# A change to a kernel

A Trainium2 kernel in Tile. Each change is traced through the code before it is run; then its result is given, and at the end why.

## The inputs

From the reference program:

~~~python
D_MODEL = 1024
BATCH = 1
SEQ = 512
DEPTH = 2
CHUNK = 64
Q_BLOCK = 128
EPS = 1e-6
ML_HEADS = 4
ML_HD = 256
ML_W = ML_HEADS * ML_HD
ML_CONV = 4
GLA_HEADS = 4
GLA_DK = 64
GLA_DV = 128
GLA_WK = GLA_HEADS * GLA_DK
GLA_W = GLA_HEADS * GLA_DV
GLA_RANK = 16
GLA_TAU = 16.0
DSA_HEADS = 4
DSA_HD = 128
DSA_W = DSA_HEADS * DSA_HD
IDX_HEADS = 8
IDX_DIM = 64
TOPK_MAX = 256
REL_BUCKETS = 32
REL_MAX_DIST = 128
D_MIX = ML_W + GLA_W + DSA_W
COLUMN_LAYOUT = (
    ('ml_q', ML_W), ('ml_k', ML_W), ('ml_v', ML_W), ('ml_o', ML_W), ('ml_z', ML_W),
    ('ml_i', ML_HEADS), ('ml_f', ML_HEADS),
    ('gla_q', GLA_WK), ('gla_k', GLA_WK), ('gla_v', GLA_W), ('gla_a', GLA_RANK), ('gla_r', GLA_W),
    ('dsa_q', DSA_W), ('dsa_k', DSA_W), ('dsa_v', DSA_W), ('dsa_z', DSA_W),
    ('idx_q', IDX_HEADS * IDX_DIM), ('idx_k', IDX_DIM), ('idx_w', IDX_HEADS),
)
N_IN = sum(width for _, width in COLUMN_LAYOUT)
kernel_name = 'hybrid_mlstm_gla_dsa_block'
def setup_inputs(seed: int = 0) -> dict:
    key = jax.random.key(seed)
    ks = jax.random.split(key, 16)
    f32 = jnp.float32
    def nrm(k, shape, scale):
        return jax.random.normal(k, shape, f32) * scale
    x = nrm(ks[0], (BATCH, SEQ, D_MODEL), 1.0)
    norm_g = 1.0 + nrm(ks[1], (DEPTH, D_MODEL), 0.02)
    w_in = nrm(ks[2], (DEPTH, D_MODEL, N_IN), D_MODEL ** -0.5)
    ml_conv_w = nrm(ks[3], (DEPTH, ML_CONV, 2 * ML_W), ML_CONV ** -0.5)
    ml_conv_b = nrm(ks[4], (DEPTH, 2 * ML_W), 0.02)
    ml_b_i = nrm(ks[5], (DEPTH, ML_HEADS), 0.1)
    ml_b_f = jnp.linspace(3.0, 6.0, ML_HEADS, dtype=f32)[None, :] + nrm(ks[6], (DEPTH, ML_HEADS), 0.1)
    ml_norm_g = 1.0 + nrm(ks[7], (DEPTH, ML_W), 0.02)
    gla_w_a = nrm(ks[8], (DEPTH, GLA_RANK, GLA_WK), GLA_RANK ** -0.5)
    gla_b_a = nrm(ks[9], (DEPTH, GLA_WK), 0.02)
    gla_norm_g = 1.0 + nrm(ks[10], (DEPTH, GLA_W), 0.02)
    dsa_q_g = 1.0 + nrm(ks[11], (DEPTH, DSA_HD), 0.02)
    dsa_k_g = 1.0 + nrm(ks[12], (DEPTH, DSA_HD), 0.02)
    w_out = nrm(ks[13], (DEPTH, D_MIX, D_MODEL), D_MIX ** -0.5)
    rel_bias = nrm(ks[14], (REL_BUCKETS, DSA_HEADS), 0.2)
    return {'x': x, 'norm_g': norm_g, 'w_in': w_in, 'ml_conv_w': ml_conv_w, 'ml_conv_b': ml_conv_b,
            'ml_b_i': ml_b_i, 'ml_b_f': ml_b_f, 'ml_norm_g': ml_norm_g, 'gla_w_a': gla_w_a,
            'gla_b_a': gla_b_a, 'gla_norm_g': gla_norm_g, 'dsa_q_g': dsa_q_g, 'dsa_k_g': dsa_k_g,
            'w_out': w_out, 'rel_bias': rel_bias}
def setup_inputs(seed=0):
    import zlib
    import numpy as np
    out = dict(_drawn_inputs(seed))
    spreads = {}
    factors = {'ml_conv_b': 7.647,
     'ml_b_i': 64.0,
     'ml_norm_g': 4.67,
     'gla_b_a': 8.0,
     'gla_norm_g': 7.009,
     'dsa_q_g': 8.0,
     'dsa_k_g': 8.0,
     'rel_bias': 19.316}
    for name, (base, spread) in spreads.items():
        noise = np.random.default_rng([zlib.crc32(name.encode()), seed]).standard_normal(out[name].shape)
        drawn = base * np.exp(spread * noise) if base else spread * noise
        out[name] = jnp.asarray(drawn.astype(out[name].dtype))
    for name, factor in factors.items():
        out[name] = (out[name] * factor).astype(out[name].dtype)
    return out
~~~

## The kernel

This version passes the check below. Parts that the changes do not touch are left out, as marked.

~~~python
import math
from contextlib import ExitStack
import numpy as np
import concourse.bass as bass
import concourse.tile as tile
from concourse import mybir
from concourse._compat import with_exitstack
F32 = mybir.dt.float32
F32R = mybir.dt.float32r
U8 = mybir.dt.uint8
BF16 = mybir.dt.bfloat16
AF = mybir.ActivationFunctionType
OP = mybir.AluOpType
AX = mybir.AxisListType
PSUM = bass.MemoryType.PSUM
DRAM = bass.MemoryType.DRAM
S = 512
D = 1024
DEPTH = 2
NB = S // 128
KT = D // 128
EPS = 1e-6
N_IN = 9312
BUCKETS = 32
OFF = dict(ml_q=0, ml_k=1024, ml_v=2048, ml_o=3072, ml_z=4096, ml_i=5120, ml_f=5124,
# ... lines 26 to 28 left out
LEVELS = (64, 32, 16, 8, 4, 2, 1)
AHEAD_LEVELS = 3
RELW = 640
NEG_INADM = -3.0e38
NEG_TAKEN = -3.3e38
NEG_CUT = -3.2e38
NEG_MASK = -1.0e30
def shape_constants():
    ident = np.eye(128, dtype=np.float32)
    s = np.arange(128)[:, None]
    l = np.arange(128)[None, :]
    lev = np.zeros((128, len(LEVELS), 128), np.float32)
    for i, h in enumerate(LEVELS):
        lev[:, i, :] = (s // (2 * h) == l // (2 * h)) & (s % (2 * h) < h) & (l % (2 * h) >= h)
    rel = np.arange(RELW) - 512
    n = np.abs(rel)
# ... lines 45 to 50 left out
    onehot = (bucket[None, :] == np.arange(BUCKETS)[:, None]).astype(np.float32)
    return {"c_ident": ident, "c_lev": lev, "c_onehot": onehot}
HALVES = (slice(0, 64), slice(64, 128))
MISC = (("idx_k", 64, 0), ("gla_a", 16, 64), ("ml_i", 4, 96), ("ml_f", 4, 100), ("idx_w", 8, 104))
def group_order():
    order = []
    def cols(name, g=0):
        order.append(("in", OFF[name] + 256 * g))
    def out(q):
        order.append(("out", 512 * q, 0))
        order.append(("out", 512 * q, 512))
    def unit(kind, g):
        if kind == "dsa":
            for n in ("dsa_q", "dsa_k", "dsa_v"):
                cols(n, g)
        else:
            for n in ML_ORDER:
                cols(n, g)
    def steps(plan):
        for step in plan:
            if step[0] == "close":
                for g in range(2):
                    cols(step[1], step[2] + g)
                out(step[3])
            else:
                unit(*step)
    cols("gla_v", 0)
# ... lines 78 to 85 left out
ML_ORDER = ("ml_o", "ml_q", "ml_k", "ml_v")
PLAN = (("ml", 0), ("ml", 1), ("ml", 2), ("close", "ml_z", 0, 0), ("ml", 3), ("close", "gla_r", 0, 2), ("dsa", 0), ("dsa", 1), ("close", "ml_z", 2, 1), ("close", "dsa_z", 0, 3))
def pack_weights(w_in, w_out):
    order = group_order()
    pack = np.zeros((DEPTH, len(order), 128, 2048), w_in.dtype)
    for layer in range(DEPTH):
        for i, spec in enumerate(order):
            dst = pack[layer, i]
            if spec[0] == "in":
                w = w_in[layer, :, spec[1]:spec[1] + 256]
                dst.reshape(128, KT, 256)[:] = w.reshape(KT, 128, 256).transpose(1, 0, 2)
            elif spec[0] == "gqk":
                d = dst.reshape(128, KT, 2, 128)
                for b, name in enumerate(("gla_q", "gla_k")):
                    w = w_in[layer, :, OFF[name] + 128 * spec[1]:OFF[name] + 128 * spec[1] + 128]
                    d[:, :, b, :] = w.reshape(KT, 128, 128).transpose(1, 0, 2)
            elif spec[0] == "out":
                w = w_out[layer, spec[1]:spec[1] + 512, spec[2]:spec[2] + 512]
                dst.reshape(128, 4, 512)[:] = w.reshape(4, 128, 512).transpose(1, 0, 2)
            else:
                d = dst[:, 0:1024].reshape(128, KT, 128)
                for name, n, at in MISC:
                    w = w_in[layer, :, OFF[name]:OFF[name] + n]
                    d[:, :, at:at + n] = w.reshape(KT, 128, n).transpose(1, 0, 2)
                dst[:, 0:1024] = d.reshape(128, 1024)
    return pack
PAR_W = 108
TICK_PE = 1.3
TICK_K, TICK_T = 4, 2
SEMAPHORE = 0.2
BEHIND = {"sel": ("dve",)}
BACKLOG = {None: 5.0, "sel": 2.0}
ALONE = ("gla", "ml", "sel", "scores")
BUFFERS = {"gla": 7, "dsa": 2, "ml": 4, "mlv": 1, "conv": 2, "qk": 2, "y": 2, "scores": 4, "gates": 5}
PRIORITY = {"conv": 0, "y": 0, "norm": 0, "split": 0, "ml": 1, "mlv": 1, "scores": 1, "gla": 2, "dsa": 2, "sel": 3}
# ... lines 121 to 135 left out
def free_size(ap):
    return math.prod(ap.shape[1:])
class Meter:
    def __init__(self, engine, name, clock):
        self.engine, self.name, self.clock = engine, name, clock
    def __getattr__(self, op):
        f = getattr(self.engine, op)
        def call(*args, **kw):
            self.clock.book(self.name, self.cost(op, args, kw))
            return f(*args, **kw)
        return call
    def cost(self, op, args, kw):
        out = args[0]
        if op == "dma_start":
            return None
        if self.name == "pe":
            if op == "transpose":
                return 0.107
            n, one_pass = free_size(out), kw["rhs"].dtype == F32R
            return max(n, 256) / 2400 if one_pass else max(4 * n, 128) / 2400
        n = free_size(args[1]) if op in ("max", "reduce_sum") else free_size(out)
        return {"act": 0.11 + n / 1250, "dve": 0.07 + n / 960, "pool": 0.1 + n / 560}[self.name]
class Clock:
    DMA = 2.5
    def __init__(self):
        self.at = dict(pe=0.0, act=0.0, dve=0.0, pool=0.0)
        self.now = 0.0
    def begin(self):
        self.now = self.at["pe"]
    def book(self, engine, cost):
        at = self.at
        if cost is None:
            self.now = max(self.now, at["pe"] + self.DMA)
            return
        at[engine] = max(at[engine], at["pe"]) + cost
        self.now = max(self.now, at[engine])
class Background:
    def __init__(self, clock, buffers):
        self.clock, self.buffers = clock, buffers
        self.tasks = []
    def add(self, gen, kind=None, ready=0.0):
        task = {"gen": gen, "done": False, "kind": kind, "started": False, "ready": ready}
        self.tasks.append(task)
        return task
    def startable(self, task):
        if task["started"]:
            return True
        active = [t["kind"] for t in self.tasks if t["started"]]
        if task["kind"] in ALONE and task["kind"] in active:
            return False
        return sum(BUFFERS.get(k, 0) for k in active + [task["kind"]]) <= self.buffers
    def start(self, gen, kind):
        task = self.add(gen, kind)
        while not self.startable(task):
            self.stall()
        self.step(task)
        return task
    def step(self, task):
        task["started"] = True
        self.clock.begin()
        after = None
        try:
            after = next(task["gen"])
        except StopIteration:
            task["done"] = True
            self.tasks.remove(task)
        task["ready"] = self.clock.at[after] if after else self.clock.now + SEMAPHORE
    def due(self, task):
        late = BACKLOG.get(task["kind"], BACKLOG[None])
        return max(task["ready"], max(self.clock.at[e] for e in BEHIND.get(task["kind"], ("act", "dve", "pool"))) - late)
    def pick(self):
        for task in sorted(self.tasks, key=lambda t: PRIORITY.get(t["kind"], 1)):
            if self.startable(task) and self.due(task) <= self.clock.at["pe"]:
                return task
    def tick(self):
        end = self.clock.at["pe"] + TICK_PE
        task = self.pick()
        while task and self.clock.at["pe"] < end:
            self.step(task)
            task = self.pick()
    def drain(self, *tasks):
        while not all(t["done"] for t in tasks):
            self.stall()
    def stall(self):
        task = self.pick()
        if task:
            self.step(task)
        else:
            self.clock.at["pe"] = min(self.due(t) for t in self.tasks if self.startable(t))
@with_exitstack
def hybrid_kernel(ctx, tc, a, out, dbg=None):
    bass_nc = tc.nc
    clock = Clock()
    class nc:
        tensor = Meter(bass_nc.tensor, "pe", clock)
        scalar = Meter(bass_nc.scalar, "act", clock)
        vector = Meter(bass_nc.vector, "dve", clock)
        gpsimd = Meter(bass_nc.gpsimd, "pool", clock)
        sync = bass_nc.sync
    def D_(name, ap):
        if dbg and name in dbg:
            nc.gpsimd.dma_start(dbg[name], ap)
    ctx.enter_context(tc.manual_schedule())
    N_T4, N_T2, N_F8, VA_BUFS = 8, 21, 2, 1
    W_BUFS, LOAD = 5, 4.5
    const = ctx.enter_context(tc.tile_pool(name="const", bufs=1))
    par = ctx.enter_context(tc.tile_pool(name="par", bufs=2))
    wp = ctx.enter_context(tc.tile_pool(name="wp", bufs=2))
    wk = ctx.enter_context(tc.tile_pool(name="wk", bufs=2))
    sm = ctx.enter_context(tc.tile_pool(name="sm", bufs=8))
    dram = ctx.enter_context(tc.tile_pool(name="dram", bufs=2, space=DRAM))
    psp = ctx.enter_context(tc.tile_pool(name="psp", bufs=3, space=PSUM))
    psa = ctx.enter_context(tc.tile_pool(name="psa", bufs=5, space=PSUM))
    def pp(name):
        return psp.tile([128, 512], F32, tag="pp", name=name)
    def pa(name):
        return psa.tile([128, 512], F32, tag="pa", name=name)
    def t4(name, n=1024):
        return wk.tile([128, 1024], F32, tag="t4", name=name, bufs=N_T4)[:, 0:n]
    def t2(name, n=512):
        return wk.tile([128, 516], F32, tag="t2", name=name, bufs=N_T2)[:, 0:n]
    def f8(name):
        return wk.tile([128, 2048], F32R, tag="f8", name=name, bufs=N_F8)
    def small(name, n=8, bufs=None):
        return sm.tile([128, n], F32, tag=f"s{n}", name=name, bufs=bufs or {1: 10, 4: 14, 8: 3}[n])
    def blocks(t, b):
        return t.rearrange("p (b c) -> p b c", b=b)
    xr = const.tile([128, NB, D], F32, name="xr")
    def load_x(sb):
        nc.sync.dma_start(xr[:, sb, :], a["x"][0, 128 * sb:128 * sb + 128, :])
    load_x(0)
    ident = const.tile([128, 128], F32, name="ident")
    nc.scalar.dma_start(ident, a["c_ident"])
    mhalf = const.tile([128, 8], F32, name="mhalf")
    nc.vector.memset(mhalf, -0.5)
    warm = const.tile([128, 8], F32, name="warm")
    nc.scalar.activation(warm, mhalf, AF.Exp)
    sel0 = const.tile([128, 128], BF16, name="sel0")
    nc.gpsimd.memset(sel0, 0.0)
    nc.gpsimd.memset(sel0[0:64, 64:128], NEG_MASK)
    selt = [sel0] + [const.tile([128, 128 * (i + 1)], BF16, name=f"sel{i}") for i in range(1, NB)]
    head = const.tile([128, 2], F32, name="head")
    nc.vector.memset(head, 0.0)
    for odd, r in enumerate(HALVES):
        nc.vector.memset(head[r, odd:odd + 1], 1.0)
    xhi = const.tile([128, KT, S], F32R, name="xhi")
    xlo = const.tile([128, KT, S], F32R, name="xlo")
    lev = const.tile([128, len(LEVELS), 128], U8, name="lev")
    def rstd_of(ss, n, dim, rs, scale=1.0):
        nc.gpsimd.tensor_scalar(rs, ss, scale / dim, scale * EPS, op0=OP.mult, op1=OP.add)
        nc.gpsimd.tensor_tensor(rs, rs, mhalf[:, :n], op=OP.pow)
    def high_part(ps, hi, gain=None):
        if gain is None:
            nc.scalar.activation(hi, ps, AF.Copy)
        else:
            for c in range(ps.shape[1]):
                nc.scalar.activation(hi[:, c], ps[:, c], AF.Copy, scale=gain[:, c:c + 1])
    def low_part(ps, hi, lo, gain=None):
        if gain is None:
            nc.vector.tensor_sub(lo, ps, hi.bitcast(F32))
        else:
            for c in range(ps.shape[1]):
                nc.vector.scalar_tensor_tensor(lo[:, c], ps[:, c], gain[:, c:c + 1], hi[:, c].bitcast(F32),
                                               op0=OP.mult, op1=OP.subtract)
    def split_task(pieces):
        for ps, hi, _ in pieces:
            high_part(ps, hi)
        yield
        for ps, hi, lo in pieces:
            low_part(ps, hi, lo)
    order = [(layer, i) + spec for layer in range(DEPTH) for i, spec in enumerate(group_order())]
    halves_of = [1 if spec[2] == "misc" else 2 for spec in order]
    to_load = [(k, half) for k in range(len(order)) for half in range(halves_of[k])]
    loaded, ready, parts, half_done = {}, {}, [], []
    state = {"held": 0, "split": 0, "used": 0, "done": 0}
    def load(limit):
        while to_load and state["held"] < limit:
            state["held"] += 1
            k, half = to_load.pop(0)
            layer, i = order[k][:2]
            raw = wp.tile([128, 1024], F32, tag="w", name=f"raw{k}_{half}", bufs=W_BUFS)
            nc.sync.dma_start(raw, a["w_pack"][layer, i, :, 1024 * half:1024 * half + 1024])
            loaded[k, half] = (raw, clock.at["pe"] + LOAD)
    def split():
        k = state["split"]
        if k == len(order):
            return
        state["split"] += 1
        ready[k] = [], []
        for half in range(halves_of[k]):
            parts.append((k,) + loaded.pop((k, half)))
    def split_part():
        if half_done:
            k, raw, hi = half_done.pop()
            lo = wp.tile([128, 1024], F32R, tag="w", name=f"lo{k}", bufs=W_BUFS)
# ... lines 331 to 336 left out
        if parts and parts[0][2] <= clock.at["pe"]:
            k, raw, _ = parts.pop(0)
            hi = wp.tile([128, 1024], F32R, tag="hi", name=f"hi{k}", bufs=4)
            nc.scalar.activation(hi, raw, AF.Copy)
            half_done.append((k, raw, hi))
    def finish_split(k):
        while any(p[0] <= k for p in parts + half_done):
            if not half_done:
                clock.at["pe"] = max(clock.at["pe"], parts[0][2])
            split_part()
    def take(kind, at=None):
        k = state["used"]
        assert order[k][2] == kind and (at is None or order[k][3] == at), (order[k], kind, at)
        state["used"] += 1
        finish_split(k)
        return ready.pop(k)
    def done_with_group():
        finish_split(state["split"] - 1)
        state["held"] -= halves_of[state["done"]]
        state["done"] += 1
        load(W_BUFS - 1)
        split()
    bg = Background(clock, N_T2 - 1)
    def tick():
        split_part()
        bg.tick()
    def mm3(ps, lh, ll, rh, rl, first, last):
        nc.tensor.matmul(ps, lhsT=lh, rhs=rh, start=first, stop=False)
        nc.tensor.matmul(ps, lhsT=lh, rhs=rl, start=False, stop=False)
        nc.tensor.matmul(ps, lhsT=ll, rhs=rh, start=False, stop=last)
    def proj_t(w, blk, s0=0):
        wh, wl = w
        ps = pp("pt")
        c = slice(128 * blk, 128 * blk + 128)
        for k in range(KT):
            mm3(ps[:, s0:S], wh[k][:, c], wl[k][:, c], xhi[:, k, s0:S], xlo[:, k, s0:S], k == 0, k == KT - 1)
            if k % TICK_T == TICK_T - 1 and k < KT - 1:
                tick()
        return ps
    def proj_n(w, pair):
        ps = pp("pn")
        for j in range(2):
            proj_n_half(ps, w, pair, j)
            if j == 0:
                tick()
        return ps
    def proj_n_half(ps, w, pair, j):
        wh, wl = w
        s = slice(128 * (2 * pair + j), 128 * (2 * pair + j) + 128)
        o = ps[:, 256 * j:256 * j + 256]
        for k in range(KT):
            mm3(o, xhi[:, k, s], xlo[:, k, s], wh[k], wl[k], k == 0, k == KT - 1)
            if k % TICK_K == TICK_K - 1 and k < KT - 1:
                tick()
    def chunks_n(name, g, f):
        w = take("in", OFF[name] + 256 * g)
        for pr in range(2):
            f(pr, proj_n(w, pr))
            if pr:
                done_with_group()
            tick()
    def chunks_two(name, f, before):
        ws = [take("in", OFF[name])]
        for pr in range(2):
            pss = [pp("pn") for _ in range(2)]
            for j in range(2):
                before(2 * pr + j)
                for g in range(2):
                    if g == len(ws):
                        ws.append(take("in", OFF[name] + 256))
                    proj_n_half(pss[g], ws[g], pr, j)
                    if j:
                        f(g, pr, pss[g])
                    if pr and j:
                        done_with_group()
                    tick()
    def chunks_t(w, f, s0=0):
        for b in range(2):
            f(b, proj_t(w, b, s0))
            if b:
                done_with_group()
            tick()
    def keep_n(name, g):
        t = blocks(t4(name), NB)
        def f(pr, ps):
            nc.scalar.activation(t[:, 2 * pr:2 * pr + 2, :], blocks(ps, 2), AF.Copy)
        chunks_n(name, g, f)
        return t
    def log_sigmoid(dst, z, tmp):
        nc.vector.scalar_tensor_tensor(tmp, z, -1.0, z, op0=OP.mult, op1=OP.min)
        yield
        nc.scalar.activation(tmp, tmp, AF.Exp)
        nc.scalar.activation(tmp, tmp, AF.Ln, bias=1.0)
        nc.scalar.activation(warm, mhalf, AF.Exp)
        yield
        nc.vector.scalar_tensor_tensor(dst, z, 0.0, tmp, op0=OP.min, op1=OP.subtract)
    skew = dram.tile([4, 128 * RELW], F32, name="skew", bufs=1)
    def bias_rows(h, n):
        rows = skew[h, 128:128 + 128 * (RELW - 1)].rearrange("(p r) -> p r", r=RELW - 1)
        return rows[:, 512 - n:512]
    def build_bias():
# ... lines 438 to 445 left out
        for c in range(2):
            n = RELW // 2
            ps = pa("psb")
            nc.tensor.matmul(ps[0:4, 0:n], lhsT=rb[:BUCKETS, 0:4], rhs=oh[:BUCKETS, n * c:n * c + n],
                             start=True, stop=True)
            nc.scalar.activation(tb[:, n * c:n * c + n], ps[0:4, 0:n], AF.Copy)
        flat = dram.tile([4, RELW], F32, name="flat", bufs=1)
        nc.gpsimd.dma_start(flat, tb)
        nc.gpsimd.dma_start(skew.rearrange("h (p r) -> h p r", r=RELW),
                            flat[:, None, :].to_broadcast([4, 128, RELW]))
        yield
    def load_levels():
        levf = t4("levf", 128 * len(LEVELS)).rearrange("p (v l) -> p v l", l=128)
        nc.scalar.dma_start(levf, a["c_lev"])
        nc.gpsimd.tensor_copy(lev, levf)
    def norm_in(gain, sb):
        xs = t4("xs")
# ... lines 463 to 466 left out
        yield
        nc.scalar.activation(xs, xr[:, sb, :], AF.Copy, scale=rs)
        yield
        split = []
        for half in range(2):
            ps = pa("psx")
            for j in range(4):
                k = 4 * half + j
                nc.tensor.transpose(ps[:, 128 * j:128 * j + 128], xs[:, 128 * k:128 * k + 128], ident)
            d = (slice(None), slice(4 * half, 4 * half + 4), slice(128 * sb, 128 * sb + 128))
            split.append((blocks(ps, 4), xhi[d], xlo[d], gain[:, 4 * half:4 * half + 4]))
            high_part(split[-1][0], split[-1][1], split[-1][3])
# ... lines 479 to 482 left out
    def load_parameters(layer):
        pv = par.tile([128, PAR_W], F32, name="pv")
        nc.scalar.dma_start(pv, a["par_pack"][layer])
        return pv
    params = []
    def norm_task(layer, sb, ready=0.0):
        return bg.add(norm_in(params[layer][:, 88:96], sb), "norm", ready)
# ... lines 490 to 502 left out
    for layer in range(DEPTH):
        L = {}
# ... lines 505 to 507 left out
        wa = par.tile([80, 256], F32, name="wa")
        nc.scalar.dma_start(wa[64:80], a["gla_w_a"][layer])
        nc.vector.tensor_scalar(gq[:, 0:1], gq[:, 0:1], 128.0 ** -0.5, None, op0=OP.mult)
        def y_part(yt, hn, ps, c0, pr):
# ... lines 512 to 518 left out
            if rs is None:
                nc.vector.tensor_tensor(d, d, blocks(zz, 2), op=OP.mult)
            else:
                n = 4 * 256 // rs.shape[1]
                for j in range(512 // n):
# ... lines 524 to 529 left out
            if not yt:
                yt.extend(blocks(f8(n), 4) for n in ("yhi", "ylo"))
            pt = pa("psy")
            for c in range(2):
                for j in range(2):
                    nc.tensor.transpose(pt[:, 256 * c + 128 * j:256 * c + 128 * j + 128],
                                        v[:, 2 * pr + j, 128 * c:128 * c + 128], ident)
            d = (slice(None), slice(c0, c0 + 2), slice(256 * pr, 256 * pr + 256))
            high_part(blocks(pt, 2), yt[0][d], gain)
            yield
            low_part(blocks(pt, 2), yt[0][d], yt[1][d], gain)
        def y_group(name, hns, g0=0):
            yt, tasks = [], []
            def part(g, pr, ps):
                tasks.append(bg.start(y_part(yt, hns[g], ps, 2 * g, pr), "y"))
            for g in range(2):
                chunks_n(name, g0 + g, lambda pr, ps: part(g, pr, ps))
            return yt, tasks
        def w_out_part(q, yt, tasks, after=None):
            ws = [take("out", 512 * q)]
            def chunk(sb, half):
                bg.drain(*tasks[sb // 2::2])
                yhi, ylo = yt
                s = slice(128 * sb, 128 * sb + 128)
                wh, wl = ws[half]
                ps = pp("pw")
                for k in range(4):
                    mm3(ps, yhi[:, k, s], ylo[:, k, s], wh[k], wl[k], k == 0, k == 3)
                    if k == 1:
                        tick()
                dst = xr[:, sb, 512 * half:512 * half + 512]
                nc.vector.tensor_tensor(dst, ps, dst, op=OP.add)
            if after is None:
                for half in range(2):
# ... lines 564 to 572 left out
            for sb, half in ((0, 0), (1, 0), (0, 1), (1, 1), (2, 0), (2, 1), (3, 0), (3, 1)):
# ... lines 574 to 576 left out
                if after == "store":
                    s = slice(128 * sb, 128 * sb + 128)
                    c = slice(512 * half, 512 * half + 512)
                    nc.sync.dma_start(out[0, s, c], xr[:, sb, c])
                elif half:
                    norms.append(norm_task(layer + 1, sb))
                tick()
        def gates_task(misc):
# ... lines 585 to 593 left out
            nc.vector.tensor_scalar(zf, zf, b_if[:, 1:2], None, op0=OP.add)
            tm = t2("tm")[0:4]
            yield from log_sigmoid(zf, zf, tm)
            bc = t2("bc")[0:4]
            nc.vector.tensor_tensor_scan(bc, zf, zf, 0.0, op0=OP.add, op1=OP.bypass)
            nc.vector.tensor_sub(gates[0:4], li, bc)
            yield
            nc.vector.tensor_tensor_scan(li, gates[0:4], gates[0:4], 0.0, op0=OP.max, op1=OP.bypass)
            nc.vector.tensor_add(tm, bc, li)
            nc.vector.tensor_scalar(li, li, -1.0, None, op0=OP.mult)
            yield
            nc.scalar.activation(gates[32:36], tm, AF.Exp, scale=-1.0)
            negm = dram.tile([4, S], F32, name="negm")
            nc.sync.dma_start(negm, li)
            L["negm"] = negm
            yield
            gn = sm.tile([128, NB, 64], F32, tag="gn", name="gn", bufs=1)
            ps = pa("psg")
            for i in range(NB):
                nc.tensor.transpose(ps[:, 64 * i:64 * i + 64], gates[:, 128 * i:128 * i + 128], ident[0:64, 0:64])
            nc.scalar.activation(gn, blocks(ps[:, 0:256], NB), AF.Copy)
            L["gn"] = gn
            D_("gates", gates)
            yield
        def index_weights(misc):
            yield
            iw = small("iw", 32, bufs=1)
            ps = pa("psw")
            for i in range(NB):
                nc.tensor.transpose(ps[:, 128 * i:128 * i + 128], misc[:, 128 * i:128 * i + 128], ident)
            nc.vector.tensor_scalar(blocks(iw, NB), blocks(ps, NB)[:, :, 104:112], 8.0 ** -0.5, None, op0=OP.mult)
            L["iw"] = iw
            yield
        accs = {}
        def scores(i, iqs, ikh, ikl):
            n = 128 * (i + 1)
            iw = L["iw"]
            acc = wk.tile([128, n], F32, tag=f"acc{i}", name=f"acc{i}", bufs=1)
            def add(h, rel):
                sc = iw[:, 8 * i + h:8 * i + h + 1]
                if h == 0:
                    nc.vector.tensor_scalar(acc, rel, sc, None, op0=OP.mult)
                else:
                    nc.vector.scalar_tensor_tensor(acc, rel, sc, acc, op0=OP.mult, op1=OP.add)
            pend = []
            for h in range(8):
                r = HALVES[h % 2]
                ps = pa("pss")
                q = iqs[h // 4][:, h % 4, 128 * (i - 1):128 * i]
                nc.tensor.matmul(ps[:, 0:n], lhsT=q, rhs=ikh[:, 0:n], start=True, stop=False)
                nc.tensor.matmul(ps[:, 0:n], lhsT=q[r], rhs=ikl[r, 0:n], start=False, stop=True)
                rel = t2("relu", n)
                nc.scalar.activation(rel, ps[:, 0:n], AF.Relu, scale=0.125)
                for p in pend:
                    add(*p)
                pend = [(h, rel)]
                yield "act"
            for p in pend:
                add(*p)
            D_(f"score{i}", acc)
            nc.gpsimd.memset(acc[0:64, n - 64:n], NEG_INADM)
            accs[i] = acc
            yield
        def select(i):
            while i not in accs:
                yield
            acc = accs[i]
            n = 128 * (i + 1)
            for r in range(16):
                m8 = small("m8", 8)
                nc.vector.max(m8, acc)
                nc.vector.match_replace(acc, m8, acc, NEG_TAKEN)
                if r % 2:
                    yield
            nc.vector.tensor_scalar(selt[i], acc, NEG_CUT, NEG_MASK, op0=OP.is_gt, op1=OP.mult)
        def qk_part(dst, ps, which, pr):
            qn = t2("qn")
            rs = small("rq", 4)
            for c in range(4):
                nc.scalar.activation(blocks(qn, 4)[:, c], blocks(ps, 4)[:, c], AF.Square, accum_out=rs[:, c:c + 1])
            nc.scalar.activation(qn, ps, AF.Copy)
            yield
            rstd_of(rs, 4, 128, rs)
            yield
            for c in range(4):
                nc.scalar.activation(blocks(qn, 4)[:, c], blocks(qn, 4)[:, c], AF.Copy, scale=rs[:, c:c + 1])
            yield
            pt = pa("psq")
            for j in range(2):
                for hh in range(2):
                    nc.tensor.transpose(pt[:, 256 * hh + 128 * j:256 * hh + 128 * j + 128],
                                        qn[:, 256 * j + 128 * hh:256 * j + 128 * hh + 128], ident)
            nc.scalar.activation(dst[:, :, 256 * pr:256 * pr + 256], blocks(pt, 2), AF.Copy,
                                 scale=gq[:, which:which + 1])
            yield
        def gla_products(lhs, rhs, cross=False):
            pss = [pa("psga"), pa("psgb")]
            for blk in range(NB):
                for seg in range(1 if cross else 2):
                    cs = slice(128 * blk + 64 * seg, 128 * blk + 64 * seg + 64)
                    cl = slice(128 * blk + 64, 128 * blk + 128) if cross else cs
                    for odd, r in enumerate(HALVES):
                        nc.tensor.matmul(pss[odd][64 * seg:64 * seg + 64, 64 * blk:64 * blk + 64],
                                         lhsT=lhs[r, cs], rhs=rhs[r, cl], start=True, stop=True)
            return [blocks(p[:, 0:256], NB) for p in pss]
        def gla_task(p, misc, q, k, gv, hns):
            za = t2("za")
            ps = pa("psz")
            nc.tensor.matmul(ps, lhsT=wa[64:80, 128 * p:128 * p + 128], rhs=misc[64:80, :], start=True, stop=True)
            nc.scalar.activation(za, ps, AF.Identity, bias=b_a[:, p:p + 1])
            yield
            ta = t2("ta")
            yield from log_sigmoid(za, za, ta)
            cum = ta
            for i in range(NB):
                c = slice(128 * i, 128 * i + 128)
                nc.vector.tensor_tensor_scan(cum[:, c], za[:, c], za[:, c], 0.0, op0=OP.add, op1=OP.bypass)
            yield
            decs, cooked = [], []
            def halves(t, hs):
                return t.rearrange("p (n t h) -> p n t h", t=2, h=hs)
            def differences(hs):
                dec = t2("dec")
                v, cv = halves(dec, hs), halves(cum, hs)
                ref = cv[:, :, 0, hs - 1:hs].to_broadcast([128, S // (2 * hs), hs])
                nc.gpsimd.tensor_tensor(v[:, :, 0, :], ref, cv[:, :, 0, :], op=OP.subtract)
                nc.gpsimd.tensor_tensor(v[:, :, 1, :], cv[:, :, 1, :], ref, op=OP.subtract)
                decs.append((dec, hs))
            def decays():
                dec, hs = decs.pop(0)
                nc.scalar.activation(dec, dec, AF.Exp, scale=1.0 / 16.0)
                cooked.append((dec, hs))
            def weigh():
                dec, hs = cooked[-1]
                v, kv, qv = (halves(t, hs) for t in (dec, k, q))
                nc.vector.tensor_tensor(v[:, :, 0, :], v[:, :, 0, :], kv[:, :, 0, :], op=OP.mult)
                nc.vector.tensor_tensor(v[:, :, 1, :], v[:, :, 1, :], qv[:, :, 1, :], op=OP.mult)
            kd = za
            c4 = blocks(cum, NB)
            el = small("el", NB)
            nc.scalar.activation(el, c4[:, :, 127], AF.Exp, scale=1.0 / 16.0)
            nc.gpsimd.tensor_tensor(blocks(kd, NB), c4[:, :, 127:128].to_broadcast([128, NB, 128]), c4, op=OP.subtract)
            differences(LEVELS[0])
            yield
            nc.scalar.activation(kd, kd, AF.Exp, scale=1.0 / 16.0)
            decays()
            differences(LEVELS[1])
            yield
            nc.vector.tensor_mul(kd, kd, k)
            qk = t2("qk")
            nc.vector.tensor_mul(qk, q, k)
            weigh()
            yield
            pt = pa("pskd")
            m = NB - 1
            for blk in range(m):
                nc.tensor.transpose(pt[:, 128 * blk:128 * blk + 128], kd[:, 128 * blk:128 * blk + 128], ident)
            kdn = t2("kdn", 128 * m)
            nc.scalar.activation(kdn, pt[:, 0:128 * m], AF.Copy)
            st = blocks(t4("st", 256 * m), m)
            nc.gpsimd.memset(st[0:64, :, 128:256], 0.0)
            nc.gpsimd.memset(st[64:128, :, 0:128], 0.0)
            yield
            pss = [blocks(pa("psst"), 2) for _ in range(2)]
            for blk in range(m):
                nc.tensor.matmul(pss[blk // 2][:, blk % 2], lhsT=kdn[:, 128 * blk:128 * blk + 128], rhs=gv[:, blk, :],
                                 start=True, stop=True)
            for blk in range(m):
                pv = pss[blk // 2][:, blk % 2]
                for hh, r in enumerate(HALVES):
                    c = slice(128 * hh, 128 * hh + 128)
                    if blk == 0:
                        nc.vector.tensor_copy(st[r, 0, c], pv[r, c])
                    else:
                        nc.vector.scalar_tensor_tensor(st[r, blk, c], st[r, blk - 1, c], el[r, blk:blk + 1], pv[r, c],
                                                       op0=OP.mult, op1=OP.add)
            att = [blocks(t2("att"), NB) for _ in range(2)]
            for odd in range(2):
                nc.gpsimd.memset(att[odd][64:128, :, 0:64], 0.0)
            yield
            ps = pa("psd")
            for blk in range(NB):
                nc.tensor.matmul(ps[:, 2 * blk:2 * blk + 2], lhsT=qk[:, 128 * blk:128 * blk + 128], rhs=head,
                                 start=True, stop=True)
            pv = blocks(ps[:, 0:2 * NB], NB)
            for odd in range(2):
                for r in HALVES:
                    nc.vector.tensor_tensor(att[odd][r, :, r], pv[r, :, odd:odd + 1].to_broadcast([64, NB, 64]),
                                            ident[r, None, r].to_broadcast([64, NB, 64]), op=OP.mult)
            yield
            for i, hs in enumerate(LEVELS):
                if i + 2 < len(LEVELS):
                    differences(LEVELS[i + 2])
                cur = cooked.pop(0)[0]
                cross = hs == 64
                for odd, pv in enumerate(gla_products(cur, cur, cross)):
                    if cross:
                        nc.scalar.activation(att[odd][0:64, :, 64:128], pv[0:64], AF.Copy)
                    else:
                        for r in HALVES:
                            nc.vector.copy_predicated(att[odd][r, :, r],
                                                      lev[r, i, None, r].to_broadcast([64, NB, 64]), pv[r])
                if decs:
                    decays()
                    yield
                    weigh()
                yield
            eb = cum
            nc.scalar.activation(eb, cum, AF.Exp, scale=1.0 / 16.0)
            yield
            nc.vector.tensor_mul(eb, eb, q)
            bg.buffers += 2
            yield
            rs = sm.tile([128, 2 * NB], F32, tag=f"rg{p}", name="rg", bufs=1)
            for bp in range(2):
                o = pa("pog")
                for j in range(2):
                    blk = 2 * bp + j
                    oj = o[:, 256 * j:256 * j + 256]
                    if blk:
                        nc.tensor.matmul(oj, lhsT=eb[:, 128 * blk:128 * blk + 128], rhs=st[:, blk - 1, :],
                                         start=True, stop=False)
                    for hh in range(2):
                        nc.tensor.matmul(oj[:, 128 * hh:128 * hh + 128], lhsT=att[hh][:, blk, :],
                                         rhs=gv[:, blk, 128 * hh:128 * hh + 128],
                                         start=blk == 0, stop=blk == 0 or hh == 1)
                d = gv[:, 2 * bp:2 * bp + 2, :]
                for c in range(4):
                    at = slice(128 * (c % 2), 128 * (c % 2) + 128)
                    nc.scalar.activation(d[:, c // 2, at], blocks(o, 4)[:, c], AF.Square,
                                         accum_out=rs[:, 4 * bp + c:4 * bp + c + 1])
                nc.scalar.activation(d, blocks(o, 2), AF.Copy)
                yield
            rstd_of(rs, 8, 128, rs, 4.0)
            hns[p] = (gv, rs, pv_[:, 104 + 2 * p:106 + 2 * p])
        def dsa_task(g, i, hh, ready, q, k, v, prev):
            while not ready():
                yield
            n = 128 * (i + 1)
            bs = t2("bs", n)
            nc.sync.dma_start(bs, bias_rows(2 * g + hh, n))
            yield
            yield
            nc.gpsimd.tensor_tensor(bs, bs, selt[i], op=OP.add)
            yield
            ps = pa("psl")
            nc.tensor.matmul(ps[:, 0:n], lhsT=q[:, hh, 128 * i:128 * i + 128], rhs=k[:, hh, 0:n],
                             start=True, stop=True)
            st4 = small("dst", 4)
            mx1, nm, rsum, rinv = (st4[:, c:c + 1] for c in range(4))
            nc.vector.tensor_tensor_reduce(bs, ps[:, 0:n], bs, 1.0, -3.0e38, op0=OP.add, op1=OP.max, accum_out=mx1)
            nc.vector.tensor_scalar(nm, mx1, -1.0, None, op0=OP.mult)
            yield
            nc.scalar.activation(bs, bs, AF.Exp, bias=nm, accum_out=rsum)
            yield
            pt = pa("pst")
            for j in range(i + 1):
                nc.tensor.transpose(pt[:, 128 * j:128 * j + 128], bs[:, 128 * j:128 * j + 128], ident)
            pT = t2("pT", n)
            nc.scalar.activation(pT, pt[:, 0:n], AF.Copy)
            nc.vector.tensor_scalar(rinv, rsum, 2.0, None, op0=OP.mult)
            nc.vector.reciprocal(rinv, rinv)
            yield
            while prev and not prev[-1]["done"]:
                yield
            o = pa("pod")[:, 0:128]
            for j in range(i + 1):
                nc.tensor.matmul(o, lhsT=pT[:, 128 * j:128 * j + 128], rhs=v[:, j, 128 * hh:128 * hh + 128],
                                 start=j == 0, stop=j == i)
            nc.vector.tensor_scalar(v[:, i, 128 * hh:128 * hh + 128], o, rinv, None, op0=OP.mult)
            yield
        def conv(dst, ps, b, ch):
            buf = t2("cbuf", 516)
            nc.gpsimd.memset(buf[:, 0:3], 0.0)
            nc.scalar.activation(buf[:, 3:515], ps, AF.Copy)
            acc = t2("cacc")
            nc.scalar.activation(acc, ps, AF.Identity, scale=cw[:, 3, ch:ch + 1], bias=cb[:, ch:ch + 1])
            yield
            for j in (2, 1, 0):
                nc.vector.scalar_tensor_tensor(acc, buf[:, j:j + 512], cw[:, j, ch:ch + 1], acc,
                                               op0=OP.mult, op1=OP.add)
            yield
            th = buf[:, 0:512]
            nc.scalar.activation(th, acc, AF.Tanh, scale=0.5)
            yield
            nc.vector.scalar_tensor_tensor(acc, th, 1.0, acc, op0=OP.add, op1=OP.mult)
            yield
            hi, lo = (t[:, b, :] for t in dst)
            high_part(acc, hi)
            yield
            low_part(acc, hi, lo)
        def ml_products(h, qT, kT, convs, got, before):
            gn = L["gn"]
            nm = t2("negm")
            nc.sync.dma_start(nm, L["negm"][h:h + 1, :].to_broadcast([128, S]))
            swp = []
            yield
            yield
            def weights(j):
                sw = t2("sw", S - 128 * j)
                nc.scalar.activation(sw, nm[:, 128 * j:S], AF.Exp, bias=gn[:, j, h:h + 1])
                return sw
            def causal(sw):
                nc.gpsimd.affine_select(sw[:, 0:128], sw[:, 0:128], pattern=[[1, 128]], compare_op=OP.is_ge,
                                        fill=0.0, base=0, channel_multiplier=-1)
# ... lines 899 to 905 left out
            for j in range(NB):
                n = S - 128 * j
                sw = nxt
                ps = pa("psS")
                for b in range(2):
                    c, e = slice(128 * j, 128 * j + 128), slice(128 * j, S)
                    mm3(ps[:, 0:n], kT[0][:, b, c], kT[1][:, b, c], qT[0][:, b, e], qT[1][:, b, e], b == 0, b == 1)
                nc.vector.scalar_tensor_tensor(sw, ps[:, 0:n], 1.0 / 64.0, sw, op0=OP.mult, op1=OP.mult)
# ... lines 914 to 918 left out
                hi, lo = (wk.tile([128, n], F32R, tag=f"sw{x}{j}", name=f"sw{x}{j}", bufs=1) for x in "hl")
# ... lines 920 to 929 left out
        def ml_values(h, got, hms):
# ... lines 931 to 937 left out
            ss = sm.tile([128, NB], F32, tag=f"rm{h}", name="rm", bufs=1)
            def square(i):
                junk = t2("mjunk", 256)
                nc.scalar.activation(junk, hm[:, i, :], AF.Square, accum_out=ss[:, i:i + 1])
            for i in range(NB):
                o = pa("pom")
                for j in range(i + 1):
                    c = slice(128 * (i - j), 128 * (i - j) + 128)
                    mm3(o[:, 0:258], swp[j][0][:, c], swp[j][1][:, c], va[0][:, j, :], va[1][:, j, :],
                        j == 0, j == i)
# ... lines 948 to 961 left out
        def keep_gv(g, pr, ps):
            nc.scalar.activation(gv[g][:, 2 * pr:2 * pr + 2, :], blocks(ps, 2), AF.Copy)
        chunks_two("gla_v", keep_gv, lambda sb: bg.drain(norms[sb]))
        norms.clear()
# ... lines 966 to 968 left out
        ps = proj_t(w, 0)
        misc = t2("misc")
        nc.scalar.activation(misc, ps, AF.Copy)
        idx = [f8(n) for n in ("idx0", "idx1")]
        iqs = [blocks(t[:, 0:1536], 4) for t in idx]
        ikh, ikl = (t[:, 1536:2048] for t in idx)
        low, high = HALVES
        t_idx = [bg.start(split_task([(ps[low], ikh[r], ikl[r]) for r in (low, high)]), "split")]
        D_("misc", misc)
# ... lines 978 to 981 left out
        def split_queries(g):
            def f(b, ps):
                t_idx.append(bg.start(query_task(iqs[g][:, 2 * b:2 * b + 2, :], ps[:, 128:512]), "split"))
            return f
        def query_task(d, ps):
            for odd, r in enumerate((low, high)):
                high_part(ps[r], d[r, odd, :])
            yield
            for odd, (r, o) in enumerate(((low, high), (high, low))):
                nc.vector.tensor_sub(d[o, odd, :], ps[r], d[r, odd, :].bitcast(F32))
        for g in range(2):
            chunks_t(take("in", OFF["idx_q"] + 256 * g), split_queries(g), 128)
# ... lines 994 to 998 left out
        def gla_unit(p):
            bg.buffers -= 2
            q, k = t2("gq"), t2("gk")
            def keep(b, ps):
                nc.scalar.activation((q, k)[b], ps, AF.Copy, scale=(0.125, 1.0)[b])
            chunks_t(take("gqk", p), keep)
            done["gla", p] = [bg.add(gla_task(p, misc, q, k, gv[p], hn_g), "gla")]
        def dsa_unit(g):
            t_qk = []
            qk = []
            for which, name in enumerate(("dsa_q", "dsa_k")):
                dst = blocks(t4("dqk"), 2)
                qk.append(dst)
                def part(pr, ps):
                    t_qk.append(bg.start(qk_part(dst, ps, which, pr), "qk"))
                chunks_n(name, g, part)
            v = keep_n("dsa_v", g)
# ... lines 1016 to 1019 left out
                    def ready(i=i):
                        return all(t["done"] for t in t_qk + [t_bias]) and (i == 0 or t_sel[i]["done"])
# ... lines 1022 to 1024 left out
        def waiting(h=None):
            return not all("products" in st for n, st in states.items() if n != h)
        def products_done(h):
            while waiting(h):
                bg.stall()
        def ml_unit(h):
            so = blocks(t4("so"), NB)
            got, dst, convs, va, t_va = {}, {}, [], [], []
            states[h] = got
            def gate(pr, ps):
                d = so[:, 2 * pr:2 * pr + 2, :]
                nc.scalar.activation(d, blocks(ps, 2), AF.Tanh, scale=0.5)
                nc.gpsimd.tensor_scalar(d, d, 0.5, 0.5, op0=OP.mult, op1=OP.add)
            def values(pr, ps):
                if not va:
                    if h:
                        bg.drain(*done["ml", h - 1])
                    va.extend(wk.tile([128, NB, 258], F32R, tag=n, name=n, bufs=VA_BUFS) for n in ("vah", "val"))
                    for t, v in zip(va, (1.0, 0.0)):
                        nc.gpsimd.memset(t[:, :, 256:258].bitcast(F32), v)
                d = (slice(None), slice(2 * pr, 2 * pr + 2), slice(0, 256))
                t_va.append(bg.start(split_task([(blocks(ps, 2), va[0][d], va[1][d])]), "split"))
            for name in ML_ORDER:
                if name == "ml_o":
                    chunks_n(name, h, gate)
                elif name == "ml_v":
                    chunks_n(name, h, values)
                    got["values"] = (so, va, t_va)
                else:
                    which = int(name == "ml_k")
                    def part(b, ps):
                        if which not in dst:
                            if not which:
                                bg.drain(t_gates, *t_scores)
                                products_done(h)
                            t = f8(name)
                            dst[which] = [blocks(t[:, 0:1024], 2), blocks(t[:, 1024:2048], 2)]
                        convs.append(bg.start(conv(dst[which], ps, b, 8 * which + 2 * h + b), "conv"))
                    chunks_t(take("in", OFF[name] + 256 * h), part)
                    if which:
                        done["ml", h] = [bg.add(ml_values(h, got, hn_m), "mlv")]
                        before = done["ml", h - 1] if h else []
                        bg.add(ml_products(h, dst[0], dst[1], convs, got, before), "ml")
        if layer == 0:
            t_bias = bg.add(build_bias())
        for p in range(2):
            gla_unit(p)
        for n, step in enumerate(PLAN):
            if step[0] != "close":
                {"dsa": dsa_unit, "ml": ml_unit}[step[0]](step[1])
# ... lines 1075 to 1079 left out
            yt, tasks = y_group(name, [hn[g0], hn[g0 + 1]], g0)
            w_out_part(quarter, yt, tasks, None if not last else "norm" if layer + 1 < DEPTH else "store")
_INS = ["x", "gla_w_a", "rel_bias"]
def host_arrays(inputs):
    arrays = {name: np.ascontiguousarray(inputs[name]) for name in _INS}
    arrays["w_pack"] = pack_weights(np.asarray(inputs["w_in"]), np.asarray(inputs["w_out"]))
    arrays["par_pack"] = pack_parameters({k: np.asarray(v) for k, v in inputs.items()})
    arrays.update(shape_constants())
    return arrays
def kernel(**inputs):
    import concourse.bacc as bacc
    from concourse.bass_utils import run_bass_kernel_spmd
    nc = bacc.Bacc("TRN2", target_bir_lowering=False, num_devices=1)
    arrays = host_arrays(inputs)
    aps = {}
    for name, v in arrays.items():
        aps[name] = nc.dram_tensor(name, v.shape, mybir.dt.from_np(v.dtype), kind="ExternalInput").ap()
    out = nc.dram_tensor("out_0_dram", (1, S, D), F32, kind="ExternalOutput").ap()
# ... lines 1098 to 1102 left out
~~~

## The check

Each version is built for the chip and then run in the instruction-level simulator with its race detector on. The run must end, and the outputs must be finite and agree with the reference within bounds. A version can fail by a data race, a semaphore race, a deadlock, NaN or inf, wrong values, a read of memory that it has not written, or a refusal by the build. The simulator fills memory that was never written with NaN and refuses most reads of bytes that still belong to an earlier tile. Tile gives a tile its slot at its first write; tiles of one tag take their slots in the order in which the code first writes them, while other ready work may be reordered; a deadlock over slots is found when the kernel is built.

## Change 1, to the kernel above

~~~diff
--- before.py
+++ after.py
@@ -686,16 +686,15 @@
             nc.scalar.activation(dst[:, :, 256 * pr:256 * pr + 256], blocks(pt, 2), AF.Copy,
                                  scale=gq[:, which:which + 1])
             yield
-        def gla_products(lhs, rhs, cross=False):
-            pss = [pa("psga"), pa("psgb")]
+        def gla_products(cur, hs):
+            pss = [pa(n)[:, 0:256].rearrange("p (b n h) -> p b n h", b=NB, h=hs) for n in ("psga", "psgb")]
             for blk in range(NB):
-                for seg in range(1 if cross else 2):
-                    cs = slice(128 * blk + 64 * seg, 128 * blk + 64 * seg + 64)
-                    cl = slice(128 * blk + 64, 128 * blk + 128) if cross else cs
-                    for odd, r in enumerate(HALVES):
-                        nc.tensor.matmul(pss[odd][64 * seg:64 * seg + 64, 64 * blk:64 * blk + 64],
-                                         lhsT=lhs[r, cs], rhs=rhs[r, cl], start=True, stop=True)
-            return [blocks(p[:, 0:256], NB) for p in pss]
+                c = slice(128 * blk, 128 * blk + 128)
+                for odd, r in enumerate(HALVES):
+                    nc.tensor.matmul(pss[odd][:, blk], lhsT=cur[r, c],
+                                     rhs=cur[r, c].rearrange("p (n t h) -> p n t h", t=2, h=hs)[:, :, 1, :],
+                                     start=True, stop=True)
+            return pss
         def gla_task(p, misc, q, k, gv, hns):
             za = t2("za")
             ps = pa("psz")
@@ -785,14 +784,13 @@
                 if i + 2 < len(LEVELS):
                     differences(LEVELS[i + 2])
                 cur = cooked.pop(0)[0]
-                cross = hs == 64
-                for odd, pv in enumerate(gla_products(cur, cur, cross)):
-                    if cross:
-                        nc.scalar.activation(att[odd][0:64, :, 64:128], pv[0:64], AF.Copy)
+                for odd, ps in enumerate(gla_products(cur, hs)):
+                    dst = att[odd].rearrange("p b (n t h) -> p b n t h", t=2, h=hs)[:, :, :, 1, :]
+                    if hs == 64:
+                        nc.scalar.activation(dst[0:64, :, 0], ps[0:64, :, 0], AF.Copy)
                     else:
-                        for r in HALVES:
-                            nc.vector.copy_predicated(att[odd][r, :, r],
-                                                      lev[r, i, None, r].to_broadcast([64, NB, 64]), pv[r])
+                        mask = lev[:, i].rearrange("p (n t h) -> p n t h", t=2, h=hs)[:, None, :, 1, :]
+                        nc.vector.copy_predicated(dst, mask.to_broadcast([128, NB, 64 // hs, hs]), ps)
                 if decs:
                     decays()
                     yield
~~~

### Trace

1. The hunks.
- Hunk 1 rewrites `gla_products(cur, hs)`. It takes the same two `pa` tiles (`psga`, `psgb`, pool `psa`), now viewed as `[128, NB, 64/hs, hs]`. It issues one matmul per (`blk`, `odd`) with `lhsT=cur[r, c]` 128 columns wide, a strided `rhs`, and output on partitions 0 to 127.
- Hunk 2 rewrites the evacuation into `att[odd]` (tag `t2`). `dst` is the second-half columns of each group. `hs == 64` uses a ScalarE copy. Other levels use one `copy_predicated` over 128 partitions with a mask cut from `lev`.

2. Shapes. `pa(n)[:, 0:256]` with `b=4, h=hs` gives n = 256/(4·hs): 1 for hs=64, 2 for 32, 8 for 8, 64 for 1. `pss[odd][:, blk]` is `[128, n, hs]`, the contiguous columns 64·blk to 64·blk+63. `rhs` splits 128 columns as `(n t h)` with t=2, so n = 64/hs again and the shape is `[64, n, hs]`. `lhsT` is `[64, 128]`, so K=64, M=128, N=64. For blk=3 the output is columns 192 to 255, bytes 768 to 1023 of a 2 KiB bank. Everything matches and stays in one bank.

3. What `cur` holds. `differences`, `decays` and `weigh` fill both halves of `dec`: `v[:, :, 0, :]` is decay times k and `v[:, :, 1, :]` is decay times q. All 512 columns on 128 partitions are written. The wider `lhsT` therefore reads written bytes only. The split `halves(t, hs)` on 512 columns agrees with the new split of a 128-column block, since 2·hs divides 128.

4. Values, hs=64. Old: `lhsT` columns 128·blk to +63 and `rhs` columns +64 to +127, copied to `att[odd][0:64, :, 64:128]`. New: `rhs[:, :, 1, :]` is columns +64 to +127, and output rows 0 to 63 come from the same `lhsT` columns. `dst[0:64, :, 0]` is `att[odd][0:64, :, 64:128]` with shape `[64, 4, 64]`, and `ps[0:64, :, 0]` is `[64, 4, 64]`. Rows 64 to 127 hold q·q products that nobody reads. The copied values are the old ones.

5. Values, hs=32. Output column (n, j) corresponds to l = 64n + 32 + j, so l runs over 32..63 and 96..127. `dst` and `mask` select the same l through the same rearrange. `lev[:, i, :]` is 1 where `s // (2 * h) == l // (2 * h)`, `s % (2 * h) < h` and `l % (2 * h) >= h`. The third term means every 1 lies in a t=1 column, so the slice drops none. At s=5, l=40 the mask is 1 and the value is k-half column 5 against q-half column 40. At s=70, l=40 the groups differ and the mask is 0.

6. Values, hs=8 and hs=1. With hs=8, (n=3, j=2) is l=58, and the mask is 1 for s = 48..55. With hs=1, n=63 is l=127, and the mask is 1 for s=126 only. `lev[:, i]` keeps the level index: i=6 is `LEVELS[6] = 1`. Both reproduce the old entries.

7. Does the wider write damage other parts of `att`? `dst` now spans the off-diagonal quadrants: `att[odd][64:128, :, 0:64]`, set to 0 by the GpSimd memset, and `att[odd][0:64, :, 64:128]`, written at i=0. For hs ≤ 32 a group of 2·hs never crosses 64, so the mask is 0 there and both keep their contents. The diagonal s = l has mask 0 at every level.

8. Is any byte under `dst` unwritten when `copy_predicated` first runs at i=1? The diagonal quadrants come from `nc.vector.tensor_tensor(att[odd][r, :, r], ...)`, the lower left from the memset, and the upper right from the copy at i=0. All four precede i=1 in program order. Tile now adds two dependencies, ScalarE copy to VectorE and GpSimd memset to VectorE. Both producers are issued earlier in the same task and wait on nothing later, so no cycle forms. The source `ps` is read over `[128, 256]`, and the four matmuls per tile write exactly that.

9. Can the unread products overflow? `cum` is a running sum of log-sigmoids, so it decreases. `ref - cv[0]` and `cv[1] - ref` are both ≤ 0, and the exponentials lie in (0, 1]. Every entry of `cur` is bounded by |q| or |k|, and the extra q·q and cross-group sums stay finite.

10. PSUM written-bits. Every matmul has `start=True, stop=True`. The Trainium skill, "PSUM — Partial Sum Buffer", states that a first matmul clears the bits, not the data, of its bank on the quadrants written. Here blk=1 clears blk=0's bits, but nothing accumulates and the data stays readable.

11. Bank collisions. `odd=0` contracts partitions 0 to 63 and `odd=1` partitions 64 to 127, two row tiles. The same page warns that different row tiles must not write one bank together. `pss[odd]` gives each its own tile, so `psga` sees only row tile 0 and `psgb` only row tile 64. Each tile is read by one engine per level, after its matmuls, through Tile's dependencies. The number and order of `pa` allocations per level remain two, so slot pressure on the five buffers is unchanged.

12. Operand legality. `lhsT` and `rhs` both start at partition 0 or both at 64, and the output starts at partition 0 with 128 columns, a 64×128 tile. `rhs` has two free dims with element steps 2·hs and 1. The Trainium skill, "SBUF — State Buffer", says later dims are element steps within the partition, and these stay inside the 516-element row. At hs=1 the step is 2 fp32 elements.

13. `copy_predicated` operands. `dst` is `[128, 4, n, hs]` with steps 128, 2·hs, 1. The mask has steps 0, 2·hs, 1 on uint8, and `ps` is contiguous. That is three free dims where the old call had two. The SBUF page speaks of a 4-D tensor layout for an operand, while a limit for this instruction is something the Trainium skill does not say. One input is in PSUM, and all operands start at partition 0, so the start-partition check on `CopyPredicated` is met. All three views are built with the same logical shape `[128, 4, 64 // hs, hs]`, including the size-1 last dim at hs=1.

14. Removed work. The per-segment matmuls and per-half copies carried no waits beyond tile dependencies, and the yields are untouched. The `Meter` costs shift: 8 matmuls at 256/2400 replace 16, which moves the interleaving of background tasks slightly. `BUFFERS` and the drains still bound the `t2` use, and no printed line shows a slot cycle arising from the shift.

15. Weighing. Values, coverage, banks and written-bits all close. Two possibilities remain open: a build refusal of the three-free-dim `copy_predicated` or the strided `rhs`, and a slot deadlock from the changed interleaving. Neither follows from a printed line. The riskiest new access is the 128-partition predicated write over the off-diagonal quadrants of `att`, closed by `s // (2 * h) == l // (2 * h)` in `lev`. The forecast is a pass.

Verdict before the run: it passes the check (chance of passing: 80 in 100).

### Result

The version passed the check.

## Why change 1 passed

A near version failed with a data race:

~~~text
PsumBankConflict: PSUM bank conflict (core 0): PE WRITE(psga_1251) and the earlier PE WRITE(psga_1251) both use PSUM bank 6, partitions 0-31, and nothing orders them: the earlier instruction is PE instruction #630 and engine PE is only synchronized with PE instructions through #609. PSUM collision: two Tensor Engine matmuls from different row tiles (stationary operands at SBUF partitions 0 and 64, tiling mode 64x128) write the same PSUM bank quadrant (partitions 0-127 and 0-127) without ordering. The PE array runs different row tiles of one tiling mode concurrently; on trn2 this is NRT error 1004 (PSUM_COLLISION) at 4 or more fp32 columns per matmul and silently wrong sums at 1-2 columns.
[cut]
~~~

From that version to this one:

~~~diff
--- before.py
+++ after.py
@@ -688,12 +688,12 @@
             yield
         def gla_products(cur, hs):
-            ps = pa("psga").rearrange("p (o b n h) -> p o b n h", o=2, b=NB, h=hs)
+            pss = [pa(n)[:, 0:256].rearrange("p (b n h) -> p b n h", b=NB, h=hs) for n in ("psga", "psgb")]
             for blk in range(NB):
                 c = slice(128 * blk, 128 * blk + 128)
                 for odd, r in enumerate(HALVES):
-                    nc.tensor.matmul(ps[:, odd, blk], lhsT=cur[r, c],
+                    nc.tensor.matmul(pss[odd][:, blk], lhsT=cur[r, c],
                                      rhs=cur[r, c].rearrange("p (n t h) -> p n t h", t=2, h=hs)[:, :, 1, :],
                                      start=True, stop=True)
-            return ps
+            return pss
         def gla_task(p, misc, q, k, gv, hns):
             za = t2("za")
@@ -785,12 +785,11 @@
                     differences(LEVELS[i + 2])
                 cur = cooked.pop(0)[0]
-                ps = gla_products(cur, hs)
-                for odd in range(2):
+                for odd, ps in enumerate(gla_products(cur, hs)):
                     dst = att[odd].rearrange("p b (n t h) -> p b n t h", t=2, h=hs)[:, :, :, 1, :]
                     if hs == 64:
-                        nc.scalar.activation(dst[0:64, :, 0], ps[0:64, odd, :, 0], AF.Copy)
+                        nc.scalar.activation(dst[0:64, :, 0], ps[0:64, :, 0], AF.Copy)
                     else:
                         mask = lev[:, i].rearrange("p (n t h) -> p n t h", t=2, h=hs)[:, None, :, 1, :]
-                        nc.vector.copy_predicated(dst, mask.to_broadcast([128, NB, 64 // hs, hs]), ps[:, odd])
+                        nc.vector.copy_predicated(dst, mask.to_broadcast([128, NB, 64 // hs, hs]), ps)
                 if decs:
                     decays()
~~~

The change widens each matmul to 128 output partitions, while the contraction alternates between `cur[0:64]` and `cur[64:128]` through `for odd, r in enumerate(HALVES)`. These are two row tiles of the 64x128 mode, issued back to back. The deciding rule is in the Trainium skill, "PSUM — Partial Sum Buffer": different row tiles must not access one bank at the same time, and disjoint columns of a bank do not help. The message reports this collision: two row tiles writing one bank quadrant without ordering.

The line `pss = [pa(n)[:, 0:256]... for n in ("psga", "psgb")]`, with the output `pss[odd][:, blk]`, keeps it right. Each row tile has its own `[128, 512]` fp32 tile, one full 2 KiB bank. The kernel before the change was protected by the same pair of tiles.

The near version packed both into one `pa("psga")` as `ps[:, odd, blk]`, columns 0 to 255 and 256 to 511. Its message names two PE writes to `psga_1251` in bank 6, with stationary operands at partitions 0 and 64, likely the `odd=0` and `odd=1` matmuls of one block. Each writes 64 columns, above the 4 at which the message gives error 1004 on trn2. A chip run of either version: not run.

The trace in hindsight. The forecast was right. Step 11 decided it: "`psga` sees only row tile 0 and `psgb` only row tile 64". Step 14 is false in part: "8 matmuls at 256/2400 replace 16". At `hs == 64` the old code ran one segment, 4·1·2 = 8 matmuls, so 16 become 8 only at the other six levels. Step 14's no-cycle remark covered only the printed lines, with parts of the kernel left out, and step 13 left the operand limit open. The result settles both doubts of step 15: the build accepted the three-free-dim `copy_predicated` and the strided `rhs`, and found no slot deadlock. How those operands behave on a chip: not run.

To carry over. When a change reshapes or merges the PSUM outputs of matmuls that contract over different partition halves, such as 0 to 63 and 64 to 127, check that each half still writes its own bank. Separate columns of one bank on the same quadrants still collide when matmuls from different row tiles of one tiling mode write them and nothing orders them.
